# A change to a kernel

A Trainium2 kernel in Tile for eight cores. Each change is traced through the code before it is run; then its result is given, and at the end why.

## The inputs

From the reference program:

~~~python
D_MODEL = 1024
BATCH = 1
SEQ = 512
DEPTH = 1
GRID_W = 64
CTX_LEN = 256
HEAD_DIM = 64
ROPE_THETA = 10000.0
NORM_EPS = 1e-6
Q_BLOCK = 128
DIFF_HEADS = 4
DIFF_V_DIM = 2 * HEAD_DIM
DIFF_WIDTH = DIFF_HEADS * DIFF_V_DIM
GQA_Q_HEADS = 8
GQA_KV_HEADS = 2
GQA_GROUP = GQA_Q_HEADS // GQA_KV_HEADS
GQA_WIDTH = GQA_Q_HEADS * HEAD_DIM
MIX_WIDTH = DIFF_WIDTH + GQA_WIDTH
GQA_KV_WIDTH = GQA_KV_HEADS * HEAD_DIM
IN_COLS = 3 * DIFF_WIDTH + GQA_WIDTH + 2 * GQA_KV_WIDTH
_IN_SPLITS = (DIFF_WIDTH, 2 * DIFF_WIDTH, 3 * DIFF_WIDTH,
              3 * DIFF_WIDTH + GQA_WIDTH, 3 * DIFF_WIDTH + GQA_WIDTH + GQA_KV_WIDTH)
PEER_HEADS = 8
PEER_N_KEYS = 128
PEER_N_EXPERTS = PEER_N_KEYS * PEER_N_KEYS
PEER_QUERY_DIM = 256
PEER_HALF = PEER_QUERY_DIM // 2
PEER_TOPK = 16
PEER_CHUNK = 128
kernel_name = "hymba_diffattn_gqa_peer_dit"
_drawn_inputs = setup_float32
def setup_float32(seed: int = 0) -> dict:
    key = jax.random.key(0)
    ks = jax.random.split(key, 24)
    D = D_MODEL
    nrm = lambda k, shape, s: jax.random.normal(k, shape, jnp.float32) * s
    return {
        "x": nrm(ks[0], (BATCH, SEQ, D), 1.0),
        "c": nrm(ks[1], (BATCH, D), 1.0),
        "ctx": nrm(ks[2], (BATCH, CTX_LEN, D), 1.0),
        "c_ctx": nrm(ks[3], (D,), 1.0),
        "w_mod": nrm(ks[4], (DEPTH, D, 6 * D), 0.5 * D ** -0.5),
        "b_mod": nrm(ks[5], (DEPTH, 6 * D), 0.01),
        "norm1_g": 1.0 + nrm(ks[6], (DEPTH, D), 0.02),
        "norm2_g": 1.0 + nrm(ks[7], (DEPTH, D), 0.02),
        "w_in": nrm(ks[8], (DEPTH, D, IN_COLS), D ** -0.5),
        "w_out": nrm(ks[9], (DEPTH, MIX_WIDTH, D), MIX_WIDTH ** -0.5),
        "diff_lq1": nrm(ks[10], (DEPTH, HEAD_DIM), 0.1),
        "diff_lk1": nrm(ks[11], (DEPTH, HEAD_DIM), 0.1),
        "diff_lq2": nrm(ks[12], (DEPTH, HEAD_DIM), 0.1),
        "diff_lk2": nrm(ks[13], (DEPTH, HEAD_DIM), 0.1),
        "diff_subln_g": 1.0 + nrm(ks[14], (DEPTH, DIFF_V_DIM), 0.02),
        "gqa_q_norm_g": 1.0 + nrm(ks[15], (DEPTH, HEAD_DIM), 0.02),
        "gqa_k_norm_g": 1.0 + nrm(ks[16], (DEPTH, HEAD_DIM), 0.02),
        "peer_wq": nrm(ks[17], (DEPTH, D, PEER_HEADS * PEER_QUERY_DIM), D ** -0.5),
        "peer_subkeys": nrm(ks[18], (DEPTH, PEER_HEADS, 2, PEER_N_KEYS, PEER_HALF), PEER_HALF ** -0.5),
        "peer_u": nrm(ks[19], (DEPTH, PEER_N_EXPERTS, D), D ** -0.5),
        "peer_v": nrm(ks[20], (DEPTH, PEER_N_EXPERTS, D), (PEER_HEADS * PEER_TOPK) ** -0.5),
        "final_norm_g": 1.0 + nrm(ks[21], (D,), 0.02),
    }
def setup_float32(seed=0):
    import zlib
    import numpy as np
    out = dict(_drawn_inputs(seed))
    spreads = {}
    factors = {'b_mod': 5.908,
     'norm1_g': 8.0,
     'norm2_g': 8.0,
     'diff_lq1': 8.0,
     'diff_lq2': 4.989,
     'diff_subln_g': 8.0,
     'gqa_q_norm_g': 8.0,
     'gqa_k_norm_g': 8.0,
     'peer_wq': 3.715,
     'peer_subkeys': 3.704,
     'peer_u': 4.157,
     'peer_v': 3.704,
     'final_norm_g': 2.743}
    for name, (base, spread) in spreads.items():
        noise = np.random.default_rng([zlib.crc32(name.encode()), seed]).standard_normal(out[name].shape)
        drawn = base * np.exp(spread * noise) if base else spread * noise
        out[name] = __import__('jax').numpy.asarray(drawn.astype(out[name].dtype))
    for name, factor in factors.items():
        out[name] = (out[name] * factor).astype(out[name].dtype)
    return out
def setup_inputs():
    return {k: jnp.asarray(v).astype(jnp.bfloat16) for k, v in setup_float32(0).items()}
~~~

## The kernel

This version passes the check below. Parts that the changes do not touch are left out, as marked.

~~~python
import contextlib
import math
import ml_dtypes
import numpy as np
import concourse.bass as bass
from concourse import mybir
BF = mybir.dt.bfloat16
F16 = mybir.dt.float16
F32 = mybir.dt.float32
U32 = mybir.dt.uint32
I32 = mybir.dt.int32
AF = mybir.ActivationFunctionType
OP = mybir.AluOpType
AX = mybir.AxisListType
EPS = 1e-6
LIMIT = 171008
KEEP = ("x1T", "h2", "gfr", "qT", "wq")
def input_shard_spec():
    eight = ("core_a", "core_b", "hbm")
    return {
        "peer_wq": (None, None, eight),
        "peer_subkeys": (None, eight, None, None, None),
        "peer_u": (None, eight, None),
        "peer_v": (None, eight, None),
    }
# ... lines 26 to 42 left out
def kernel(tc, ins, outs):
    nc = tc.nc
    V, S, P, T, SY = nc.vector, nc.scalar, nc.gpsimd, nc.tensor, nc.sync
# ... lines 46 to 52 left out
    iota = np.tile(np.arange(128, dtype=np.float32), (128, 1))
    iota16 = np.tile(np.repeat(np.arange(16, dtype=np.float32), 16), (128, 1))
# ... lines 55 to 59 left out
    with contextlib.ExitStack() as st:
# ... lines 61 to 64 left out
        def bank(shape, dt, name, tag="b"):
            return ps.tile(shape, dt, name=name, tag=tag, bufs=2)
        def bank2(name):
            return ps.tile([128, 1024], F32, name=name, tag="s2", bufs=2)
        held, freed = [], []
        def big(shape, dt, name):
            size = -(-int(np.prod(shape[1:])) * mybir.dt.size(dt) // 32) * 32
            if size <= 600 or name in KEEP:
                return fx.tile(shape, dt, name=name)
# ... lines 74 to 76 left out
            for lo in spots:
                hi = lo + size
                if hi > LIMIT or any(a < hi and lo < b for a, b, _ in held):
                    continue
                age = max([n + 1 for n, (a, b) in enumerate(freed) if a < hi and lo < b], default=0)
                key = (age, lo if size > 2100 else -lo, lo)
                if best is None or key < best:
# ... lines 84 to 87 left out
            return cp.tile(shape, dt, name=name, offset=lo)
        def done(*names):
            for n in names:
                for h in [x for x in held if x[2] == n]:
                    held.remove(h)
                    freed.append(h[:2])
# ... lines 94 to 104 left out
        def send(dst, src, i, **kw):
            inc = cc.remote_dma_broadcast_einops(dst, src, remote_sem=sem[i], **kw)
            cc.wait_inc(sem[i], inc, acquire=[dst])
# ... lines 108 to 131 left out
        QL = big([128, 4, 2, 128], F16, "QL")
        P.memset(QL[:], 0.0)
        def rsqrt_mean(dst, src, n):
            S.activation(dst, src, AF.Ln, scale=1.0 / n, bias=epst[: dst.shape[0], :])
            S.activation(dst, dst, AF.Exp, scale=-0.5)
# ... lines 137 to 145 left out
        CV = big([128, 8, 2, 2], F16, "CV")
# ... lines 147 to 207 left out
        def sq(q):
            junk = wk.tile([128, 1024], BF, name="junk", bufs=1)
            S.activation(junk[:], xn[q // 2][:, q % 2, :], AF.Square, accum_out=ss[:, q : q + 1])
        def xtrans(q):
            xp = bank([128, 8, 128], BF, "xp", tag="u")
            for k in range(8):
                T.transpose(xp[:, k, :], xn[q // 2][:, q % 2, k * 128 : (k + 1) * 128], idb)
            return xp
        def xcopy(q, xp, copy):
            copy(xT[:, :, q * 128 : (q + 1) * 128], xp[:])
        def gram(dst, q):
            for k in range(8):
                xq = xT[:, k, q * 128 : (q + 1) * 128]
                T.matmul(dst, lhsT=xq, rhs=xq, start=(k == 0), stop=(k == 7))
        def diag(q, src):
            junkd = wk.tile([128, 128], BF, name="junkd", bufs=1)
            V.scalar_tensor_tensor(junkd[:], src, 1.0, idb, op0=OP.mult, op1=OP.mult, accum_out=ss[:, q : q + 1])
        def ln_mean(dst, src):
            S.activation(dst, src, AF.Ln, scale=1.0 / 1024, bias=epst[:])
# ... lines 227 to 237 left out
        A = big([128, 8, 2], F32, "A")
        AH = big([128, 8, 2], F32, "AH")
        AL = big([128, 8, 2], F32, "AL")
        B = big([128, 8, 2], F32, "B")
        SH = big([128, 8, 2, 2], F16, "SH")
# ... lines 243 to 252 left out
        FH = [big([128, 8, 128], F16, f"FH{i}") for i in range(3)]
        FL = [big([128, 8, 128], F16, f"FL{i}") for i in range(3)]
        FV = [big([128, 8, 192], F16, f"FV{i}") for i in range(2)]
        def fold_hi(i, c0, w, ks):
            for k in ks:
                V.tensor_scalar_mul(FH[i][:, k, :], wi[:, k, c0 : c0 + 128], AH[:, k, w : w + 1])
        def fold_act(i, c0, w, ks):
            for k in ks:
                S.activation(FL[i][:, k, :], wi[:, k, c0 : c0 + 128], AF.Copy, scale=AL[:, k, w : w + 1])
        def fold(i, c0, w):
            fold_hi(i, c0, w, range(8))
            for k in range(0, 8, 2):
                V.tensor_scalar_mul(FL[i][:, k, :], wi[:, k, c0 : c0 + 128], AL[:, k, w : w + 1])
            fold_act(i, c0, w, range(1, 8, 2))
# ... lines 267 to 271 left out
        COL = (0, 128, 256, 320)
        def shift(b0, b1):
            for b in range(b0, b1):
                for k in range(8):
                    T.matmul(shp[:, b, :, :], lhsT=wi[:, k, COL[b] : COL[b] + 128], rhs=SH[:, k, :, :], start=(k == 0), stop=(k == 7))
        def shift_evac(b0, b1):
            V.tensor_reduce(shs[:, b0:b1, :], shp[:, b0:b1, :, :], axis=AX.X, op=OP.add)
            V.tensor_copy(shx[:, 0, b0:b1, :], shs[:, b0:b1, :])
            V.tensor_sub(shx[:, 1, b0:b1, :], shs[:, b0:b1, :], shx[:, 0, b0:b1, :])
        def spread(dst, parts):
            for w, b, o in parts:
                i0 = 64 if b == 3 else 0
                for a in range(2):
                    T.matmul(dst[:, o : o + 128 - i0], lhsT=shx[:, a, b, w : w + 1].to_broadcast([128, 128]), rhs=idh[:, i0:128], start=(a == 0), stop=(a == 1))
# ... lines 286 to 288 left out
        def keep_warm(n, rhs, lhsT):
            warm = bank([128, 512], F32, "warm", tag="s2")
            for _ in range(n):
                T.matmul(warm[:], lhsT=lhsT, rhs=rhs, start=True, stop=True)
# ... lines 293 to 298 left out
        CT = big([128, 2, 4, 2, 64], F32, "CT")
        ST = big([128, 2, 4, 2, 64], F32, "ST")
# ... lines 301 to 312 left out
        def fold_v(w, k0, k1):
            P.tensor_mul(FV[w][:, k0:k1, :], wi[:, k0:k1, 256:448], A[:, k0:k1, w].unsqueeze(2).to_broadcast([128, k1 - k0, 192]))
        done("xn0", "xn1", "xn2", "rope")
        Y = big([128, 2, 4, 2, 64], F32, "Y")
        Yc = big([128, 2, 2, 64], F32, "Yc")
        VV = big([128, 6, 192], F16, "VV")
        ssg = big([128, 10], F32, "ssg")
        rsg = big([128, 10], F32, "rsg")
        Z = big([128, 2, 4, 2, 64], F32, "Z")
        t2 = big([128, 2, 4, 2, 64], F32, "t2")
        sqc = big([128, 2, 64], F32, "sqc")
        QH = big([128, 4, 2, 2, 64], F16, "QH")
        KN = big([128, 6, 2, 2, 64], F16, "KN")
        KT = [big([128, 768], F16, f"KT{hd}") for hd in range(2)]
        QHT = [big([128, 2, 512], F16, f"QT{hd}") for hd in range(2)]
        PK, PQ, PV = [None] * 2, [None] * 2, [None] * 3
        def project(dst, q, parts):
            for n_, W_ in enumerate(parts):
                for k in range(8):
                    T.matmul(dst, lhsT=xT[:, k, q * 128 : (q + 1) * 128], rhs=W_[:, k, :],
                             start=(n_ == 0 and k == 0), stop=(n_ == len(parts) - 1 and k == 7))
        fh = lambda t: t.rearrange("p h d -> p (h d)")
        def split_k(sl, Zk, E=V):
            S.copy(KN[:, sl, :, 0, :], Zk)
            E.tensor_sub(KN[:, sl, :, 1, :], Zk, KN[:, sl, :, 0, :])
        def trans_k(lo, n, copy):
            kp = bank([128, 2, n * 128], F16, "kp", tag="u")
            for hd in range(2):
                for j in range(n):
                    T.transpose(kp[:, hd, j * 128 : (j + 1) * 128], KN[:, lo + j, hd, :, :].rearrange("p a d -> p (a d)"), idh[:])
            for hd in range(2):
                (copy or (S.copy if hd else V.tensor_copy))(KT[hd][:, lo * 128 : (lo + n) * 128], kp[:, hd, :])
        def split_q_hi(sl):
            zf = Z[:, 0, sl, :, :].rearrange("p q h d -> p (q h) d")
            qh = QH[:, sl, :, :, :].rearrange("p q h a d -> p (q h) a d")
            for a in range(2):
                S.copy(qh[:, :, a, :], zf)
        def split_q_lo(sl):
            V.tensor_sub(QL[:, sl, :, 0:64], Z[:, 0, sl, :, :], QH[:, sl, :, 0, :])
        def trans_q(a):
            qps = bank([128, 2, 2, 256], F16, "qp", tag="u" if a else "b")
            for hd in range(2):
                qp = qps[:, hd, :, :]
                for j in range(2):
                    T.transpose(qp[:, 0, j * 128 : (j + 1) * 128], QH[:, 2 * a + j, hd, :, :].rearrange("p a d -> p (a d)"), idh[:])
                    T.transpose(qp[:, 1, j * 128 : (j + 1) * 128], QL[:, 2 * a + j, hd, :], idh[:])
            return qps
        def evac_q(a, qps):
            for hd in range(2):
                (S.copy if hd else V.tensor_copy)(QHT[hd][:, :, a * 256 : (a + 1) * 256], qps[:, hd, :, :])
        def rope_views(g, j):
            sl = slice(2 * j, 2 * j + 2)
            f = lambda t: t[:, g, sl, :, :].rearrange("p q h d -> p (q h d)")
            hv = lambda t: f(t).rearrange("p (a h i) -> p a h i", h=2, i=16)
            return sl, f, hv
        sqxs = {}
        def rope_t2(g, j):
            sl, f, hv = rope_views(g, j)
            sqx = sqxs[g, j] = wk.tile([128, 2, 64], F32, name="sqx", bufs=2)
            S.activation(sqx[:], Y[:, g, sl, 1, :], AF.Square)
            V.tensor_mul(hv(t2)[:, :, 0, :], hv(Y)[:, :, 1, :], hv(ST)[:, :, 0, :])
            V.tensor_mul(hv(t2)[:, :, 1, :], hv(Y)[:, :, 0, :], hv(ST)[:, :, 1, :])
        def rope_red(g, j, o):
            V.tensor_reduce(ssg[:, o : o + 2], sqxs[g, j][:], axis=AX.X, op=OP.add)
        def rope_swap(g, j, o):
            rope_t2(g, j)
            rope_red(g, j, o)
        def rope_mul(g, j, E=V):
            sl, f, hv = rope_views(g, j)
            E.tensor_mul(f(Z), f(Y), f(CT))
        def rope_add(g, j, E=V):
            sl, f, hv = rope_views(g, j)
            E.tensor_add(f(Z), f(Z), f(t2))
        def rope_sum(g, j):
            rope_mul(g, j)
            rope_add(g, j)
        def rope_norm(g, j, o, E=V):
            Zg = Z[:, g, 2 * j : 2 * j + 2, 1, :]
            E.tensor_mul(Zg, Zg, rsg[:, o : o + 2].unsqueeze(2).to_broadcast([128, 2, 64]))
        def rs_norm(o, n):
            rsqrt_mean(rsg[:, o : o + n], ssg[:, o : o + n], 64)
        def evac(g, j):
            src, off = (PK[j], shb_k[:, 0, :]) if g else (PQ[j], shb_v[:, 0:128])
            (PK if g else PQ)[j] = None
            for i in range(2):
                q = 2 * j + i
                V.scalar_tensor_tensor(fh(Y[:, g, q, :, :]), src[:, i * 128 : (i + 1) * 128], rs[:, 2 + q : 3 + q], off, op0=OP.mult, op1=OP.add)
        def project_v(t):
            if PV[t // 2] is None:
                PV[t // 2] = bank([128, 384], F32, "pv")
            project(PV[t // 2][:, (t % 2) * 192 : (t % 2 + 1) * 192], t, (FV[1 if t < 2 else 0],))
        def evac_v(t):
            o = 320 if t < 2 else 128
            V.scalar_tensor_tensor(VV[:, t, :], PV[t // 2][:, (t % 2) * 192 : (t % 2 + 1) * 192], rs[:, t : t + 1],
                                   shb_v[:, o : o + 192], op0=OP.mult, op1=OP.add)
            if t % 2:
                PV[t // 2] = None
        def mod2_part(mps2, j):
            for k in range(8):
                T.matmul(mps2[:, j, :], lhsT=wm2[:, k, j * 128 : (j + 1) * 128], rhs=CV[:, k, :, 0], start=(k == 0), stop=(k == 7))
# ... lines 413 to 525 left out
        def score(u):
            hd, q = u % 2, u // 2
            sp = sps[u] = bank2("sp")
            for a in range(2):
                lq = QHT[hd][:, a, q * 128 : (q + 1) * 128]
                T.matmul(sp[:, 0:512], lhsT=lq, rhs=KT[hd][:, 0:512], start=(a == 0), stop=(a == 1))
                T.matmul(sp[:, 512:768], lhsT=lq, rhs=KT[hd][:, 512:768], start=(a == 0), stop=(a == 1))
        def soft(u):
            sp = sps.pop(u)
            nm = wk.tile([128, 1], F32, name="nm", bufs=4)
            V.tensor_reduce(nm[:], sp[:, 0:768], axis=AX.X, op=OP.max, negate=True)
            sm = wk.tile([128, 1], F32, name="sm", bufs=6)
            S.activation(pts[u % 4][:], sp[:, 0:768], AF.Exp, bias=nm[:], accum_out=sm[:])
            st_[u] = sm
        def ptrans(u):
            pp = pps[u] = bank([128, 768], F16, "pp", tag="u")
            for kt in range(6):
                T.transpose(pp[:, kt * 128 : (kt + 1) * 128], pts[u % 4][:, kt * 128 : (kt + 1) * 128], idh[:])
        def pcopy(u):
            (S.copy if u == 2 else V.tensor_copy)(pTs[u % 3][:], pps.pop(u)[:])
            V.reciprocal(st_[u][:], st_[u][:])
        def values(u):
            hd, q = u % 2, u // 2
            c0, c1 = (0, 128) if hd == 0 else (128, 192)
            op_ = bank([128, 128], F32, "op_")
            for kt in range(6):
                T.matmul(op_[:, 0 : c1 - c0], lhsT=pTs[u % 3][:, kt * 128 : (kt + 1) * 128], rhs=VV[:, kt, c0:c1], start=(kt == 0), stop=(kt == 5))
            S.activation(osb[:, q, c0:c1], op_[:, 0 : c1 - c0], AF.Copy, scale=st_[u][:])
# ... lines 554 to 557 left out
        pick32 = big([128, 64], F32, "pick32")
        def lam(step):
            if step == 0:
                lv = lamv[:].rearrange("p (a b) d -> p a b d", b=2)
                V.tensor_mul(lpr[:], lv[:, :, 0, :], lv[:, :, 1, :])
            elif step == 1:
                V.tensor_reduce(ls[:], lpr[:], axis=AX.X, op=OP.add)
                S.activation(ls[:], ls[:], AF.Exp)
            elif step == 2:
                V.scalar_tensor_tensor(nlam[:], ls[:, 1:2], -lam_init, ls[:, 0:1], op0=OP.add, op1=OP.subtract)
            elif step == 3:
                idw = idb.rearrange("p (r s t) -> p r s t", r=4, s=2)
                V.scalar_tensor_tensor(pick32[:].rearrange("p (r t) -> p r t", r=4), idw[:, :, 1, :], nlam[:], idw[:, :, 0, :], op0=OP.mult, op1=OP.add)
            elif step == 4:
                V.tensor_copy(pick[:, 0, :], pick32[:])
            else:
# ... lines 574 to 635 left out
        def u_load(c, after=None):
            uT.append(big([128, 8, 256], BF, f"uT{c}"))
            uns.append(big([128, 2, 1024], BF, f"un{c}"))
            if after is not None:
                P.tensor_copy(uns[c][:, 0, 0:1], after)
            SY.dma_start(out=uns[c][:], in_=u_src[:, c * 2 : c * 2 + 2, :])
        ups = {}
        def u_mm(i):
            up = ups[i] = bank([128, 8, 128], BF, "up", tag="u")[:]
            for k in range(8):
                T.transpose(up[:, k, :], uns[i // 2][:, i % 2, k * 128 : (k + 1) * 128], idb)
        pairs = {}
        def u_half(i):
            j = i % 2
            pair = pairs.pop(i) if j else bank([128, 2, 8, 128], BF, "up2", tag="s2")
            if not j:
                pairs[i + 1] = pair
            ups[i] = pair[:, j, :, :]
            for k in range(8):
                T.transpose(pair[:, j, k, :], uns[i // 2][:, j, k * 128 : (k + 1) * 128], idb)
        def u_pair(i):
            u_half(i)
            u_half(i + 1)
        def u_copy(i, eng):
            eng(uT[i // 2][:, :, (i % 2) * 128 : (i % 2 + 1) * 128], ups.pop(i))
            if i % 2 == 1:
                done(f"un{i // 2}")
# ... lines 663 to 684 left out
        OT = big([128, 2, 4, 4, 16], F16, "OT")
# ... lines 686 to 696 left out
        def out_proj(part):
            for dt in range(8):
                for h in range(4):
                    T.matmul(xps_[dt // 4][:, dt % 4, :], lhsT=wo[:, part * 4 + h, dt * 128 : (dt + 1) * 128], rhs=OT[:, part, :, h, :],
                             start=(part == 1 and dt % 4 == 0 and h == 0), stop=(part == 0 and dt % 4 == 3 and h == 3))
        out_proj(1)
        u_half(3)
# ... lines 704 to 771 left out
        def hk(k):
            return hT[k // 4][:, :, k % 4 * 64 : (k % 4 + 1) * 64]
        qT = big([128, 2, 4, 8, 16], F16, "qT")
        qps_ = [bank([128, 8, 4, 16], F32, "qp_") for _ in range(2)]
        def queries(half):
            for a in range(2):
                for k in range(4 * half, 4 * half + 4):
                    T.matmul(qps_[a][:], lhsT=wq[:, k, a * 128 : (a + 1) * 128], rhs=hk(k), start=(k == 0), stop=(k == 7))
# ... lines 780 to 783 left out
            (S.copy if a else V.tensor_copy)(qT[:, a, :, :, :].rearrange("p q r t -> p r q t"), qp_[:])
        del qp_, qps_
        scs, tops, parts = {}, {}, {}
        def route_scores(q):
            sc = bank([128, 2, 128], F32, "sc")
            for a in range(2):
                T.matmul(sc[:, a, :], lhsT=qT[:, a, q, :, :].rearrange("p r t -> p (r t)"), rhs=skT[:, a, :], start=True, stop=True)
            scs[q] = sc
        def route_top(q):
            sc = scs[q]
            v16 = wk.tile([128, 2, 16], F32, name="v16")
            ix = wk.tile([128, 2, 16], U32, name="ix")
            w1 = wk.tile([128, 2, 128], F32, name="w1", bufs=1)
            both = range(2)
            for a in both:
                V.max(v16[:, a, 0:8], sc[:, a, :])
            for a in both:
                V.match_replace(w1[:, a, :], in_to_replace=v16[:, a, 0:8], in_values=sc[:, a, :], imm_value=-3e38)
            for a in both:
                V.max_index(ix[:, a, 0:8], v16[:, a, 0:8], sc[:, a, :])
            for a in both:
                V.max(v16[:, a, 8:16], w1[:, a, :])
            for a in both:
                V.max_index(ix[:, a, 8:16], v16[:, a, 8:16], w1[:, a, :])
            tops[q] = v16, ix
        def route_pairs(q):
            v16, ix = tops[q]
            ixf = wk.tile([128, 2, 16], BF, name="ixf")
            V.tensor_copy(ixf[:], ix[:])
            cand = wk.tile([128, 16, 16], F32, name="cand")
            V.tensor_tensor(cand[:], v16[:, 0, :].unsqueeze(2).to_broadcast([128, 16, 16]),
                            v16[:, 1, :].unsqueeze(1).to_broadcast([128, 16, 16]), op=OP.add)
            cf = cand[:].rearrange("p a b -> p (a b)")
            best = wk.tile([128, 16], F32, name="best")
            pos = wk.tile([128, 16], U32, name="pos")
            w2 = wk.tile([128, 256], F32, name="w2")
            V.max(best[:, 0:8], cf)
            V.max_index(pos[:, 0:8], best[:, 0:8], cf)
            V.match_replace(w2[:], in_to_replace=best[:, 0:8], in_values=cf, imm_value=-3e38)
            V.max(best[:, 8:16], w2[:])
            V.max_index(pos[:, 8:16], best[:, 8:16], w2[:])
            ex = wk.tile([128, 16], F32, name="ex")
            zs = wk.tile([128, 1], F32, name="zs")
            V.tensor_scalar(ex[:], best[:], best[:, 0:1], None, op0=OP.subtract)
            P.tensor_tensor(ex[:], ebase[:], ex[:], op=OP.pow)
            ab = wk.tile([128, 2, 16], U32, name="ab")
            V.tensor_scalar(ab[:, 0, :], pos[:], 4, None, op0=OP.logical_shift_right)
            V.tensor_scalar(ab[:, 1, :], pos[:], 15, None, op0=OP.bitwise_and)
            abf = wk.tile([128, 2, 16], BF, name="abf")
            V.tensor_copy(abf[:], ab[:])
            ct = wk.tile([128, 3, 16], BF, name="ct")
            eq = wk.tile([128, 2, 16, 16], BF, name="eq")
            V.tensor_tensor(eq[:], abf[:].unsqueeze(2).to_broadcast([128, 2, 16, 16]),
                            iofx.unsqueeze(1).to_broadcast([128, 2, 16, 16]), op=OP.is_equal)
            V.tensor_mul(eq[:], eq[:], ixf[:].unsqueeze(3).to_broadcast([128, 2, 16, 16]))
            with nc.allow_low_precision("key indices below 128 are exact in bf16"):
                V.tensor_reduce(ct[:, 0:2, :], eq[:].rearrange("p c a k -> p c k a"), axis=AX.X, op=OP.add)
            parts[q] = ct, ex, zs
        def route_gate(q):
            ct, ex, zs = parts[q]
            V.tensor_reduce(zs[:], ex[:], axis=AX.X, op=OP.add)
            V.reciprocal(zs[:], zs[:])
            V.tensor_scalar_mul(ct[:, 2, :], ex[:], zs[:])
        def route_send(q):
            ct = parts[q][0]
            tp = bank([16, 3, 128], BF, "tp")
            for a in range(3):
                T.transpose(tp[:, a, :], ct[:, a, :], idb)
            cto = wk.tile([16, 3, 128], BF, name="cto", bufs=4)
            V.tensor_copy(cto[:], tp[:])
            send(cr[q][:], cto[:], 4 + q, rearrange="R k c (S t) -> S (R k) c t")
        hot = {}
        def one_hot(q):
            At = big([128, 128, 16], BF, f"At{q}")
            Bt = big([128, 128, 16], BF, f"Bt{q}")
            bc = lambda c: cr[q][:, c, :].unsqueeze(1).to_broadcast([128, 128, 16])
            V.tensor_tensor(Bt[:], iox[:], bc(1), op=OP.is_equal)
            V.tensor_tensor(At[:], iox[:], bc(0), op=OP.is_equal)
            hot[q] = At, Bt, big([128, 8, 16, 16], BF, f"Gs{q}")
        def one_hot_gate(q):
            At = hot[q][0]
            V.tensor_tensor(At[:], At[:], cr[q][:, 2, :].unsqueeze(1).to_broadcast([128, 128, 16]), op=OP.mult)
        def gates(q, part, n):
            At, Bt, Gs = hot[q]
            for g in range(part * n, part * n + n, n):
                gps = bank2("gps")[:].rearrange("p (t f) -> p t f", t=8) if n == 8 else bank([128, 4, 128], F32, "gps4", tag="u")[:]
                for t in range(n):
                    T.matmul(gps[:, t, :], lhsT=Bt[:, :, g + t], rhs=At[:, :, g + t], start=True, stop=True)
                S.copy(Gs[:, :, :, g : g + n].rearrange("p s i t -> p t (s i)"), gps)
            if part == 16 // n - 1:
                send(Gr[q][:], Gs[:].rearrange("p s i t -> p s (i t)"), 8 + q, rearrange="R p S f -> S p R f")
                done(f"At{q}", f"Bt{q}", f"Gs{q}")
        vt = []
        v_src = ins["peer_v"][0].rearrange("(i p) d -> p i d", p=128)
        aps = {}
        def expert_mm(i, k0, k1):
            ap_ = aps[i] = aps.get(i) or bank([128, 8, 4, 16], F32, "ap_", tag="u")
            for k in range(k0, k1):
                T.matmul(ap_[:], lhsT=uT[i // 2][:, k, (i % 2) * 128 : (i % 2 + 1) * 128], rhs=hk(k), start=(k == 0), stop=(k == 7))
        def expert_act(i):
            S.activation(act[:, :, i, :].rearrange("p q (r t) -> p r q t", t=16), aps.pop(i)[:], AF.Gelu)
            if i % 2 == 0:
                t = big([128, 2, 1024], BF, f"vt{i // 2}")
                S.copy(t[:, 0, 0:1], act[:, 0, i, 0:1])
                SY.dma_start(out=t[:], in_=v_src[:, i : i + 2, :])
                vt.append(t)
            else:
                done(f"uT{i // 2}")
        Ws = {}
        def weigh(q, lo, hi):
            if lo == 0:
                Ws[q] = big([128, 16, 128], BF, f"W{q}")
            V.tensor_mul(Ws[q][:, lo:hi, :].rearrange("p i (r t) -> p i r t", t=16),
                         act[:, q, lo:hi, :].rearrange("p i (r t) -> p i r t", t=16),
                         Gr[q][:].rearrange("p r (i t) -> p i r t", t=16)[:, lo:hi])
        for i in range(16):
            if i:
                expert_mm(i, 0, 8)
            else:
                expert_mm(i, 0, 4)
                route_scores(0)
                expert_mm(i, 4, 8)
            expert_act(i)
            if i == 0:
                route_scores(1)
                route_top(0)
                route_pairs(0)
                route_gate(0)
            if i == 4:
                route_send(0)
                route_top(1)
                route_pairs(1)
                one_hot(0)
                route_gate(1)
                one_hot_gate(0)
            if i == 8:
                route_scores(2)
            if i == 9:
                route_send(1)
                route_top(2)
                route_pairs(2)
                one_hot(1)
                route_gate(2)
                one_hot_gate(1)
            if i in (10, 11):
                gates(0, i - 10, 8)
            if i == 12:
                route_scores(3)
            if i == 14:
                route_send(2)
                weigh(0, 0, 8)
                gates(1, 0, 8)
                route_top(3)
        gates(1, 1, 8)
        S.preload_act_table_set("natural_log_exp_and_others")
        weigh(0, 8, 16)
        one_hot(2)
        one_hot_gate(2)
        ysum = {}
        add = big([128, 4, 128], F32, "add")
        def finish_sum(q):
            y = wk.tile([128, 128], F32, name="y")
            if q < 3:
                V.tensor_add(add[:], pr[q][:, 0:4, :], pr[q][:, 4:8, :])
                V.tensor_add(add[:, 0:2, :], add[:, 0:2, :], add[:, 2:4, :])
                V.tensor_add(y[:], add[:, 0, :], add[:, 1, :])
                V.tensor_mul(y[:], y[:], gfr[:])
            else:
                rp_ = bank([128, 128], F32, "rp_")
                for g in range(8):
                    T.matmul(rp_[:], lhsT=rselb[:, g, :], rhs=pr[q][:, g, :], start=(g == 0), stop=(g == 7))
                V.tensor_mul(y[:], rp_[:], gfr[:])
            V.tensor_add(y[:], y[:], x1g[:, q, :])
            ysq = wk.tile([128, 128], F32, name="ysq")
            ys = wk.tile([128, 1], F32, name="ys")
            S.activation(ysq[:], y[:], AF.Square, accum_out=ys[:])
            ysum[q] = y, ys
        def finish_norm(q):
            y, ys = ysum[q]
            yp = bank([128, 1], F32, "yp")
            T.matmul(yp[:], lhsT=blk8, rhs=ys[:], start=True, stop=True)
            yr_s = wk.tile([128, 1], F32, name="yr_s")
            rsqrt_mean(yr_s[:], yp[:], 1024)
            yo = wk.tile([128, 128], BF, name="yo")
            V.scalar_tensor_tensor(yo[:], y[:], yr_s[:], gfw[:], op0=OP.mult, op1=OP.mult)
            send(yr[q][:], yo[:], 20 + q, repeat="R (g p) f -> S (R p) (g f)", sizes={"g": 8})
            SY.dma_start(out=out[0, q * 128 : (q + 1) * 128, :], in_=yr[q][:])
        for q in range(4):
            for h in range(2):
                n = 2 * q + h
                vp = bank([128, 512], F32, "vp", tag="s2")
                pb = wk.tile([128, 512], BF, name="pb", bufs=4)
                for i in range(16):
                    step = 16 * n + i
                    if step == 8:
                        weigh(1, 0, 16)
                        route_pairs(3)
                        route_gate(3)
                    if step == 42:
                        route_send(3)
                    if step == 44:
                        one_hot(3)
                    if step == 48:
                        one_hot_gate(3)
                    if step in (20, 24, 28, 32):
                        gates(2, (step - 20) // 4, 4)
                    if step in (64, 68, 72, 76):
                        gates(3, (step - 64) // 4, 4)
                    if i == 8 and q and h:
                        finish_norm(q - 1)
                    T.matmul(vp[:], lhsT=Ws[q][:, i, :], rhs=vt[i // 2][:, i % 2, h * 512 : (h + 1) * 512], start=(i == 0), stop=(i == 15))
                S.copy(pb[:], vp[:])
                if q < 3:
                    send(pr[q][64 * h : 64 * h + 64, :, :], pb[:], 12 + n, rearrange="R (S t) (g f) -> S (g t) R f", sizes={"g": 4})
                else:
                    send(pr[q][:, 4 * h : 4 * h + 4, :].rearrange("p g f -> p (g f)"), pb[:], 12 + n, rearrange="R (S p) f -> S (R p) f")
                if h == 0 and q:
                    finish_sum(q - 1)
                    if q < 3:
                        weigh(q + 1, 0, 16)
        finish_sum(3)
        finish_norm(3)
        ms.__exit__(None, None, None)
~~~

## The check

Each version is built for the chip and then run in the instruction-level simulator with its race detector on. The run must end, and the outputs must be finite and agree with the reference within bounds. A version can fail by a data race, a semaphore race, a deadlock, NaN or inf, wrong values, a read of memory that it has not written, or a refusal by the build. The simulator fills memory that was never written with NaN and refuses most reads of bytes that still belong to an earlier tile. Tile gives a tile its slot at its first write; tiles of one tag take their slots in the order in which the code first writes them, while other ready work may be reordered; a deadlock over slots is found when the kernel is built.

## Change 1, to the kernel above

~~~diff
--- before.py
+++ after.py
@@ -981,9 +981,12 @@
                         route_gate(3)
                     if step == 42:
                         route_send(3)
+                    if i == 12 and q and h == 0:
+                        finish_sum(q - 1)
+                        if q < 3:
+                            weigh(q + 1, 0, 16)
                     if step == 44:
                         one_hot(3)
-                    if step == 48:
                         one_hot_gate(3)
                     if step in (20, 24, 28, 32):
                         gates(2, (step - 20) // 4, 4)
@@ -997,10 +1000,6 @@
                     send(pr[q][64 * h : 64 * h + 64, :, :], pb[:], 12 + n, rearrange="R (S t) (g f) -> S (g t) R f", sizes={"g": 4})
                 else:
                     send(pr[q][:, 4 * h : 4 * h + 4, :].rearrange("p g f -> p (g f)"), pb[:], 12 + n, rearrange="R (S p) f -> S (R p) f")
-                if h == 0 and q:
-                    finish_sum(q - 1)
-                    if q < 3:
-                        weigh(q + 1, 0, 16)
         finish_sum(3)
         finish_norm(3)
         ms.__exit__(None, None, None)
~~~

### Trace

1. The diff, hunk by hunk.
 - Added at `if i == 12 and q and h == 0`: `finish_sum(q - 1)` and, for q < 3, `weigh(q + 1, 0, 16)`. They touch `pr[q-1]`, `add`, `gfr`, `x1g`, wk tags `y`, `ysq`, `ys`, bank `rp_` (only for argument 3), `Gr[q+1]`, `act` and `W{q+1}`.
 - `if step == 48:` is removed, so `one_hot_gate(3)` follows `one_hot(3)` at step 44. It touches `At3` and `cr[3]`.
 - The old block after the `pb` send, with the same two calls, is removed.

2. Trip numbers: step = 16n + i with n = 2q + h. The new block fires with n = 2, 4, 6 and i = 12, so at steps 44, 76 and 108. The old block ran after steps 47, 79 and 111.

3. Does `finish_sum(q - 1)` find its data? At step 44 it reads `pr[0]`. The sends into `pr[0]` are numbers 12 and 13, each followed by `cc.wait_inc(sem[i], inc, acquire=[dst])`, issued after steps 15 and 31. Both precede step 44. At 76, `pr[1]` was sent after 47 and 63; at 108, `pr[2]` after 79 and 95. Those two waits cover both halves each time.

4. `finish_norm(q - 1)` runs at i == 8 of h = 1, steps 56, 88 and 120, and pops `ysum[q - 1]` written at 44, 76 and 108. The entry exists in time. The `y` tile keeps one write per q, and `finish_sum(3)` stays after the loop, so the tag order of `y` and `ys` is unchanged.

5. Does `one_hot_gate(3)` at step 44 have `cr[3]`? `route_send(3)` at step 42 sends into `cr[3]` and waits; both one-hot calls come after it and `one_hot(3)` already reads `cr[3]`. `At3` is written by `one_hot(3)` just before. That hunk closes on the wait at step 42.

6. At step 44 q = 1, so `weigh(2, 0, 16)` reads `Gr[2]`. `gates(2, ...)` is called at 20, 24, 28 and 32 with parts 0 to 3. For n = 4, `part == 16 // n - 1` is `part == 3`, so the send and wait for `Gr[2]` are at step 32. Twelve steps remain; `Gr[2]` is filled before the read.

7. At step 76 q = 2, so `weigh(3, 0, 16)` reads `Gr[3]`. Who writes `Gr[3]` before it? `gates(3, (step - 64) // 4, 4)` runs at 64, 68, 72 and 76, parts 0, 1, 2, 3. Only part 3 executes `send(Gr[q][:], ..., 8 + q, ...)`, so the send is at step 76. Within the body the new block stands above `if step in (64, 68, 72, 76)`. The order at step 76 is therefore `finish_sum(1)`, `weigh(3)`, then `gates(3, 3, 4)` with its send and wait.

8. Could Tile still order the read after the arrival? Dependencies follow the order in which accesses are written: the read precedes the acquire on `Gr[3]`, so it is at most a write-after-read edge. No semaphore holds `V.tensor_mul(Ws[q][...], act..., Gr[q]...)` back for the data. The old place, after step 79, had the acquire behind it.

9. Is there another writer of `Gr[3]`? The only printed writer is that send; each `Gr[q]` is its own indexed buffer with semaphore 8 + q. How `Gr` is allocated, and whether it is given an initial fill, is left out. Without a fill the bytes hold NaN or an earlier tile's contents, and the read is of memory never written for this tile.

10. Is this also a race? Peers write `Gr[3]` remotely, and no local read is ordered before their writes. That is a second fault on the same bytes; the read itself comes before any data, since the core's own send of parts 0 to 15 is still to be issued.

11. Space: `W3` is 16·128·2 = 4096 bytes, and is now asked for before `done(f"At{q}", f"Bt{q}", f"Gs{q}")` frees three tiles of 4096 bytes at step 76. `W2` is asked for ahead of `At3`. The total depends on `big`'s partly omitted lines, so it cannot be formed. Nothing printed shows a refusal.

12. At step 108 q = 3, so no weigh follows, and `finish_sum(2)` uses complete `pr[2]`.

13. Weighing: the hunks at 44 and 108 hold. The read of `Gr[3]` at step 76 precedes its only printed fill on every schedule. The forecast is an unwritten-memory read first, with NaN in `W3` and a race with the peers' writes as the other shapes of the same fault.

Verdict before the run: it reads memory that it has not written, or goes out of bounds (chance of passing: 4 in 100).

### Result

The version read memory that it had not written, or went out of bounds.

~~~text
concourse.bass_interp.WorkerFailure: Worker process crashed during simulation: 1 (exit code 1), 2 (exit code 1), 7 (exit code 1)
Worker 1 raised RuntimeError: Attempt to read data for sbuf tensor Gr3_118 (id: 18) accessed memory that's uninitialized
(The other workers' errors are in this exception's `raised`, and on stderr.)
~~~

## Trying a fix

Steps 7 and 9 found it: `Gr3_118` in the message is `Gr[3]`, read by `weigh(3, 0, 16)` ahead of `gates(3, 3, 4)` in trip 76. The repair must place the block below both `gates` calls, keeping i == 12 for `finish_sum` and `weigh`.

~~~diff
--- before.py
+++ after.py
@@ -982,8 +982,4 @@
                     if step == 42:
                         route_send(3)
-                    if i == 12 and q and h == 0:
-                        finish_sum(q - 1)
-                        if q < 3:
-                            weigh(q + 1, 0, 16)
                     if step == 44:
                         one_hot(3)
@@ -993,4 +989,8 @@
                     if step in (64, 68, 72, 76):
                         gates(3, (step - 64) // 4, 4)
+                    if i == 12 and q and h == 0:
+                        finish_sum(q - 1)
+                        if q < 3:
+                            weigh(q + 1, 0, 16)
                     if i == 8 and q and h:
                         finish_norm(q - 1)
~~~

At step 76 the send and its acquire on `Gr[3]` now precede the multiply, which waits for the arrival. `W3` follows `done` of `At3`, `Bt3` and `Gs3`, and `W2` follows those three tiles' requests at step 44, so `big` sees the passing version's request order. The remaining risk is a fault hidden behind the crash, such as the earlier `pr` reads; both `pr` halves are announced before each of them. A pass is likely. Chance of passing: 93 in 100.

The patched version passed the check.

The run confirms that placing the block below both `gates` calls suffices in the simulator; the patched version was not run on a chip. It cures the fault, because the multiply now waits for `Gr[3]`. The steps 44, 76 and 108 and the joined `one_hot_gate(3)` stay, though no run tested either hunk alone. Given up are the place of `finish_sum(1)` ahead of `gates(3, 3, 4)` and the place of `finish_sum(0)` and `weigh(2, 0, 16)` ahead of `one_hot(3)` at step 44. The try's "must place the block below both `gates` calls" is too strict: the fault asks only that `weigh(3, 0, 16)` stand below `gates(3, 3, 4)`. Moving only that call is inferred to be enough.

## Why change 1 failed

The deciding rule is a settled fact about the tools: `wait_inc` by default executes nothing, and of this core's reads and writes of the acquired buffer only the later ones wait. Before the change the call stood after step 79, behind the acquire. A chip would be harmed: VectorE could multiply by stale gates, and the Trainium skill's page "Trainium Architecture — The Big Picture" calls unsynchronised access to the same memory a real hazard.

The trace in hindsight. The forecast was right, by the true cause. Step 7 decided it, with step 8 giving the rule.

Step 10 is false twice. "parts 0 to 15": at n = 4 the parts are 0 to 3, and only part 3 sends. "the read itself comes before any data": peers push without waiting for this core's own send, so some slices may have landed first. Step 13's "on every schedule" holds for this core's own send, not for the peers' pushes.

Step 4 has two slips that do not touch the verdict. `finish_norm` does not pop: `y, ys = ysum[q]` only indexes. `y` is one tile per q, but it is written three times for q < 3 and twice for q = 3, not once.

Step 9 left a possible initial fill of `Gr` open; the message settles that the read met bytes without one. The race of step 10 was not reported; the patched version does not have it, since `weigh(3, 0, 16)` follows the acquire. Step 11's space doubt rested on the partly omitted `big`; the failing version got as far as simulation, and the patched version passed.

To carry over. When a consumer is moved earlier inside a stepped loop, compute its step for every trip and compare it with the step, and the place within that step, where the last part's send and `wait_inc` of its input are written.
